# A change to a kernel

A Trainium2 kernel in Tile. Each change is traced through the code before it is run; then its result is given, and at the end why.

## The inputs

From the reference program:

~~~python
D_MODEL = 1024
BATCH = 1
SEQ = 1024
DEPTH = 1
HEAD_DIM = 64
D_ATTN = D_MODEL // 2
D_RWKV = D_MODEL - D_ATTN
D_MIX = D_ATTN + D_RWKV
N_ATTN_HEADS = D_ATTN // HEAD_DIM
N_RWKV_HEADS = D_RWKV // HEAD_DIM
DILATED_BRANCHES = ((128, 1), (512, 4), (2048, 16))
Q_BLOCK = 128
LORA_DECAY = 32
LORA_AAA = 32
LORA_MV = 32
LORA_GATE = 96
D_FF = 4 * D_MODEL
NORM_EPS = 1e-6
GN_EPS = 64e-5
N_SHIFT = 3 * D_RWKV + LORA_DECAY + LORA_AAA + LORA_GATE
N_COLS_FIRST = 3 * D_ATTN + N_SHIFT
N_COLS_REST = N_COLS_FIRST + LORA_MV
kernel_name = "hybrid_dilated_attn_rwkv7_sandwich"
_drawn_inputs = setup_inputs
def setup_inputs(seed: int = 0) -> dict:
    key = jax.random.key(seed)
    ks = iter(jax.random.split(key, 40))
    f32 = jnp.float32
    nrm = lambda shape, scale: jax.random.normal(next(ks), shape, f32) * scale
    gain = lambda shape: 1.0 + nrm(shape, 0.05)
    L1 = DEPTH - 1
    return {
        "x": nrm((BATCH, SEQ, D_MODEL), 1.0),
        "norm_mix_pre": gain((DEPTH, D_MODEL)),
        "norm_mix_post": gain((DEPTH, D_MODEL)),
        "norm_ffn_pre": gain((DEPTH, D_MODEL)),
        "norm_ffn_post": gain((DEPTH, D_MODEL)),
        "w_in_first": nrm((D_MODEL, N_COLS_FIRST), D_MODEL ** -0.5),
        "w_in_rest": nrm((L1, D_MODEL, N_COLS_REST), D_MODEL ** -0.5),
        "mu_shift": jax.random.uniform(next(ks), (DEPTH, N_SHIFT), f32),
        "mu_shift_mv": jax.random.uniform(next(ks), (L1, LORA_MV), f32),
        "attn_out_gain": gain((DEPTH, D_ATTN)),
        "decay_w0": jax.random.uniform(next(ks), (DEPTH, D_RWKV), f32, -5.0, 0.0),
        "decay_up": nrm((DEPTH, LORA_DECAY, D_RWKV), 0.5 * LORA_DECAY ** -0.5),
        "aaa_a0": nrm((DEPTH, D_RWKV), 0.1),
        "aaa_up": nrm((DEPTH, LORA_AAA, D_RWKV), 0.5 * LORA_AAA ** -0.5),
        "mv_v0": nrm((L1, D_RWKV), 0.5),
        "mv_up": nrm((L1, LORA_MV, D_RWKV), 0.5 * LORA_MV ** -0.5),
        "gate_up": nrm((DEPTH, LORA_GATE, D_RWKV), LORA_GATE ** -0.5),
        "k_k": 0.85 + nrm((DEPTH, D_RWKV), 0.1),
        "k_a": 1.0 + nrm((DEPTH, D_RWKV), 0.1),
        "r_k": nrm((DEPTH, N_RWKV_HEADS, HEAD_DIM), 0.1),
        "gn_w": gain((DEPTH, D_RWKV)),
        "gn_b": nrm((DEPTH, D_RWKV), 0.02),
        "w_out": nrm((DEPTH, D_MIX, D_MODEL), D_MIX ** -0.5),
        "w_ffn_up": nrm((DEPTH, D_MODEL, D_FF), D_MODEL ** -0.5),
        "w_ffn_down": nrm((DEPTH, D_FF, D_MODEL), D_FF ** -0.5),
    }
def setup_inputs(seed=0):
    import zlib
    import numpy as np
    out = dict(_drawn_inputs(seed))
    spreads = {}
    factors = {'decay_up': 5.252, 'aaa_a0': 3.836, 'gn_w': 3.302, 'gn_b': 8.0}
    for name, (base, spread) in spreads.items():
        noise = np.random.default_rng([zlib.crc32(name.encode()), seed]).standard_normal(out[name].shape)
        drawn = base * np.exp(spread * noise) if base else spread * noise
        out[name] = __import__('jax').numpy.asarray(drawn.astype(out[name].dtype))
    for name, factor in factors.items():
        out[name] = (out[name] * factor).astype(out[name].dtype)
    return out
~~~

## The kernel

This version passes the check below. Parts that the changes do not touch are left out, as marked.

~~~python
import math
import numpy as np
import concourse.bass as bass
import concourse.tile as tile
from concourse import mybir
F32 = mybir.dt.float32
F32R = mybir.dt.float32r
I32 = mybir.dt.int32
AF = mybir.ActivationFunctionType
OP = mybir.AluOpType
AX = mybir.AxisListType
PSUM = bass.MemoryType.PSUM
DRAM = bass.MemoryType.DRAM
P = 128
S = 1024
D = 1024
# ... lines 17 to 27 left out
PRI = (300, 600, 3500, 2500)
PC_GPRE, PC_GFFN, PC_GATT, PC_MU, PC_MUL = 0, 8, 16, 20, 32
PC_W0, PC_A0, PC_KK, PC_KA, PC_RK, PC_N = 34, 38, 42, 46, 50, 54
CC_ID, CC_BONE, CC_MASK, CC_MK32, CC_MN, CC_N = 0, 128, 130, 258, 322, 386
def hybrid_kernel(tc, x, par, cst, strip, win, wup_lora, gup, gnwb, grow, wout, wup, wdown, out, dbg=None):
    nc = tc.nc
    PE, V, A, G = nc.tensor, nc.vector, nc.scalar, nc.gpsimd
    dbg = dbg or {}
    def mm(o, lhsT, rhs, start=True, stop=True):
        return PE.matmul(o, lhsT, rhs, start=start, stop=stop, skip_group_check=True)
# ... lines 38 to 41 left out
    with (
        tc.tile_pool(name="const", bufs=1) as cp,
        tc.tile_pool(name="stage", bufs=2) as stg,
        tc.tile_pool(name="small", bufs=2) as sm,
        tc.tile_pool(name="psum", bufs=2, space=PSUM) as ps,
        tc.tile_pool(name="dram", bufs=1, space=DRAM) as dp,
    ):
        c = cp.tile([P, CC_N], F32, name="cst")
        pr = cp.tile([P, PC_N], F32, name="par")
        ident = c[:, CC_ID:CC_ID + 128]
        bone = c[:, CC_BONE:CC_BONE + 2]
        mask = c[:, CC_MASK:CC_MASK + 128].rearrange("p (a t) -> p a t", a=2)
        def rsqrt(y, xin, n, nm, tg=""):
            p = xin.shape[0]
            ti = sm.tile([P, 64], I32, name=f"rsi_{nm}", tag="rsi" + tg)[:p, :n]
            m = sm.tile([P, 64], F32, name=f"rsm_{nm}", tag="rsm" + tg)[:p, :n]
            V.tensor_scalar(ti, xin.bitcast(I32), 1, None, op0=OP.logical_shift_right)
            V.tensor_scalar(y.bitcast(I32), ti, -1, MAGIC, op0=OP.mult, op1=OP.add)
            for _ in range(3):
                V.tensor_tensor(m, y, y, OP.mult)
                V.scalar_tensor_tensor(m, m, -0.5, xin, OP.mult, OP.mult)
                V.scalar_tensor_tensor(y, m, 1.5, y, OP.add, OP.mult)
# ... lines 64 to 79 left out
        t_d = dp.tile([2, 512, S], F32, name="t_d")
        zs_d = dp.tile([24, P, S], F32, name="zs_d")
        ar_d = dp.tile([8, P, 2, 4, P], F32, name="ar_d")
        bk_d = dp.tile([8, P, 2, 4, P], F32, name="bk_d")
        v_d = dp.tile([S, 512], F32, name="v_d")
        vc_d = dp.tile([S, 512], F32, name="vc_d")
        n_d = [dp.tile([32, 4160], F32, name=f"n_d{i}") for i in range(2)]
        z_d = [dp.tile([32, 4160], F32, name=f"z_d{i}") for i in range(2)]
        zp_d = dp.tile([8, 64, 2, 4, 2, 64], F32, name="zp_d")
        left = tc.tile_pool(name="hT", bufs=1)
        hpool = left.__enter__()
        hT = hpool.tile([P, 2, KB, S], F32R, name="hT", tag="big")
        ev_ctx = tc.tile_pool(name="ev", bufs=2)
        evp = ev_ctx.__enter__()
        def gcopy(dst, src):
            G.tensor_scalar(dst, src, 1.0, 0.0, op0=OP.mult, op1=OP.add)
        def load_w(src, nm):
            raw = stg.tile([P, KB, P], F32, name=f"wr_{nm}", tag="wr")
            nc.sync.dma_start(raw, src)
            hi = stg.tile([P, KB, P], F32R, name=f"wh_{nm}", tag="wh")
            lo = stg.tile([P, KB, P], F32R, name=f"wl_{nm}", tag="wl")
            A.activation(hi, raw, AF.Copy)
# ... lines 102 to 109 left out
        def proj(nm, blk, evac):
            raw, hi, lo = load_w(wslab(blk), nm)
            G.tensor_tensor(lo, raw, hi.bitcast(F32), OP.subtract)
# ... lines 113 to 116 left out
        mu1 = cp.tile([P, 14], F32, name="mu1")
        zl = l0.tile([P, S], F32, name="zl")
        z2 = l0.tile([32, S + 1], F32, name="z2")
        with tc.tile_pool(name="xin", bufs=1, side="right") as xp:
# ... lines 121 to 129 left out
            def norm_x(t):
                xt, tt = xs[t], slice(t * P, (t + 1) * P)
                sq = xp.tile([P, D], mybir.dt.bfloat16, name=f"xsq{t}", tag="sq")
                A.activation(sq, xt, AF.Square, accum_out=ss[:, t:t + 1])
# ... lines 134 to 141 left out
                for q in range(2):
# ... lines 143 to 148 left out
                    A.activation(hT[:, 0, qs, tt], pt, AF.Copy)
                    V.tensor_tensor(hT[:, 1, qs, tt], pt, hT[:, 0, qs, tt].bitcast(F32), OP.subtract)
            def shift_evac(dst, pz, hf, mu, mu_1, carry):
                o = hf * 512
                A.activation(dst[:, o:o + 512], pz, AF.Copy, scale=mu_1)
                if hf == 0:
                    V.tensor_scalar(carry, pz[:, 511:512], mu, None, op0=OP.mult)
                else:
                    V.tensor_tensor(dst[:, o:o + 1], dst[:, o:o + 1], carry, OP.add)
                V.scalar_tensor_tensor(dst[:, o + 1:o + 512], pz[:, 0:511], mu, dst[:, o + 1:o + 512], OP.mult, OP.add)
# ... lines 159 to 161 left out
            for hf in range(2):
                pg = ps.tile([P, 512], F32, name=f"gp{hf}", tag="z")
                mm(pg, one, gpre[0:1, hf * 512:hf * 512 + 512])
# ... lines 165 to 167 left out
            G.tensor_tensor(lo1, raw1, hi1.bitcast(F32), OP.subtract)
            load_x(2)
            load_x(3)
            nc.sync.dma_start(pr, par)
# ... lines 172 to 174 left out
            V.tensor_tensor(hi2[:, :, 32:64], raw2[:, :, 32:64], hi2[:, :, 0:32].bitcast(F32), OP.subtract)
# ... lines 176 to 178 left out
            V.tensor_scalar(mu1, pr[:, PC_MU:PC_MU + 14], -1.0, 1.0, op0=OP.mult, op1=OP.add)
            cl = sm.tile([P, 1], F32, name="carl", tag="carry")
            V.memset(z2[:, 0:1], 0.0)
            def low1(hf):
                shift_evac(zl, proj_mm("L1", hf, hi1, lo1), hf, pr[:, PC_MUL:PC_MUL + 1], mu1[:, 12:13], cl)
            def low2(hf):
                pz = ps.tile([P, 512], F32, name=f"z_L2_{hf}", tag="z")
                ts = slice(hf * 512, hf * 512 + 512)
                for k in range(KB):
                    for q in range(2):
                        mm(pz, hi2[:, k, :], hT[:, q, k, ts], k == 0 and q == 0, k == KB - 1 and q == 1)
                zt = xp.tile([32, 512], F32, name=f"zt{hf}", tag="zt")
                A.activation(zt, pz[32:64, :], AF.Copy)
                V.tensor_tensor(z2[:, 1 + hf * 512:513 + hf * 512], pz[0:32, :], zt, OP.add)
# ... lines 193 to 199 left out
            shift_evac(zl, pz, 0, pr[:, PC_MUL:PC_MUL + 1], mu1[:, 12:13], cl)
# ... lines 201 to 205 left out
            scanm = l0.tile([P, S], F32, name="scanm")
            G.memset(scanm, 1.0)
            G.memset(scanm[:, 0:S:64], 0.0)
# ... lines 209 to 222 left out
            V.tensor_tensor(LU[64:128], lur[64:128], luh[64:128].bitcast(F32), OP.subtract)
            V.tensor_tensor(gl, gr, gh.bitcast(F32), OP.subtract)
            zero = l0.tile([P, 520], F32, name="zero")
            G.memset(zero, 0.0)
            for i in range(2):
                for q in range(2):
                    nc.sync.dma_start(z_d[i][16 * q:16 * q + 16].rearrange("p (a b) -> (p a) b", b=520), zero)
            low1(1)
            TW = l0.tile([P, S], F32R, name="TW")
            TA = l0.tile([P, S], F32R, name="TA")
            th = l0.tile([32, S], F32, name="th")
            xa0 = l0.tile([32, S], F32, name="xa0")
            A.activation(th, zl[0:32], AF.Tanh)
            V.tensor_copy(xa0, zl[32:64])
            for dst, src in ((TW, th), (TA, xa0)):
                for r in (0, 64):
                    A.activation(dst[r:r + 32], src, AF.Copy)
                for r in (32, 96):
                    V.tensor_tensor(dst[r:r + 32], src, dst[0:32].bitcast(F32), OP.subtract)
            low2(1)
        w0h = cp.tile([P, 8], F32, name="w0h")
        V.tensor_scalar(w0h, pr[:, PC_W0:PC_W0 + 8], 0.5, None, op0=OP.mult)
        ka2 = cp.tile([P, 8], F32, name="ka2")
        V.tensor_scalar(ka2[:, 0:4], pr[:, PC_KA:PC_KA + 4], 0.5, None, op0=OP.mult)
        V.tensor_scalar(ka2[:, 4:8], pr[:, PC_KA:PC_KA + 4], -0.5, 1.0, op0=OP.mult, op1=OP.add)
        maskn = c[:, CC_MN:CC_MN + 64]
        mk32 = cp.tile([P, 64], I32, name="mk32")
        V.tensor_copy(mk32, c[:, CC_MK32:CC_MK32 + 64])
# ... lines 251 to 256 stand in the diff
                    for hf in range(2):
                        pw = ps.tile([P, 512], F32, name=f"pw_{b}_{q}_{hf}", tag="w")
                        mm(pw, LU[:, q, b * P:(b + 1) * P], T_[:, hf * 512:hf * 512 + 512])
                        A.activation(tl2[:, hf * 512:hf * 512 + 512], pw, AF.Tanh, scale=0.5, bias=w0h[:, 4 * q + b:4 * q + b + 1])
                    if q == 0:
                        G.tensor_scalar(tl2, tl2, 1.0, 1.0, op0=OP.mult, op1=OP.add)
                        cm = lp.tile([P, S], F32, name=f"cm{b}", tag="cm")
# ... lines 264 to 283 stand in the diff
                mm3(pg, sgh[:, tt], sgl[:, tt], gh, gl, True, True)
# ... lines 285 to 291 stand in the diff
        def d_blk(d):
            v = d[0:32]
            return bass.AP(tensor=v.tensor, offset=v.offset, ap=[[1040, P], [64, 16], [1, 16]])
        R = {}
        own = (slice(0, 64), slice(64, 128))
        lo, hi = own
        fl = lambda ap: ap.rearrange("p a t -> p (a t)")
        c8 = lambda ap: ap.rearrange("p (c t) -> p c t", t=64)
        bc = lambda ap, n: ap.unsqueeze(2).to_broadcast([ap.shape[0], ap.shape[1], n])
        def t5(name, tag, bufs=1):
# ... lines 302 to 327 stand in the diff
                V.tensor_copy(c8(nb), bc(n2[:, 8 * f:8 * f + 8], 64))
                for t in range(4):
                    PE.transpose(pn[f][:, t * P:(t + 1) * P], nb[:, t * P:(t + 1) * P], ident)
            AB = []
            for f in range(2):
                k_, cum, tha, r_ = T[f]
                Pt = R["p"].tile([P, 8, 65], F32, name=f"P{p}_{f}", tag="P")
                G.memset(Pt[:, :, 0:1], 1.0)
                A.activation(Pt[:, :, 1:65], c8(cum), AF.Exp, scale=-DECAY)
                A.activation(cum, cum, AF.Exp, scale=DECAY)
                for h in range(2):
# ... lines 339 to 362 stand in the diff
                    for h in range(2):
                        mm(pN[own[h], cc], bk[own[h], cc, 0, :], ar[own[h], cc, 0, :])
                V.tensor_tensor(N[:, 8 * f:8 * f + 8], pN, maskn.unsqueeze(1).to_broadcast([P, 8, 64]), OP.mult)
# ... lines 366 to 380 stand in the diff
            G.memset(Zt, 0.0)
            Zf, Gf = fl(Zt), fl(Gt)
            G.memset(Zf[:, 0:256:17], 1.0)
            V.tensor_copy(Zf[:, 1:255:17], Gf[:, 1:255:17])
            tmp = R["p"].tile([P, 256], F32, name=f"tmp{p}", tag="tmp")
            for i in range(13, -1, -1):
                nj, nk = 14 - i, 15 - i
                t = tmp[:, :nj * nk].rearrange("p (j k) -> p j k", j=nj)
                V.tensor_tensor(t, Gt[:, i, i + 1:].unsqueeze(1).to_broadcast([P, nj, nk]),
# ... lines 390 to 401 stand in the diff
                for cc in range(8):
                    for h in (0, 64):
                        mm(pu[h:h + 64, cc], N[h:h + 64, 8 * f + cc], X[h:h + 64, 8 * f + cc])
                A.activation(W[:, fs], pu, AF.Copy)
            yield 2.4, 1.5
            for f in range(2):
                fs = slice(8 * f, 8 * f + 8)
                pu = bank(f"qu2_{p}_{f}", "bc"[f])
                for cc in range(8):
                    for h in (0, 64):
                        mm(pu[h:h + 64, cc], W[h:h + 64, 8 * f + cc], Z[h:h + 64, 8 * f + cc])
                V.copy_predicated(Z[:, fs], mk32.unsqueeze(1).to_broadcast([P, 8, 64]), pu)
            V.transpose(fl(X), fl(Z))
            yield 2.4, 4.0
            pu = bank(f"qu3_{p}", "b", (P, 16, 32))
            for cc in range(16):
                for h in (0, 64):
                    mm(pu[h + 32:h + 64, cc], N[h:h + 32, cc, 32:64], X[h:h + 32, cc, 0:32])
            for h in (0, 64):
                A.activation(W[h + 32:h + 64, :, 0:32], pu[h + 32:h + 64], AF.Copy)
            yield 1.4, 1.8
            pu = bank(f"qu4_{p}", "c", (P, 16, 32))
            for cc in range(16):
                for h in (0, 64):
                    mm(pu[h:h + 32, cc], W[h + 32:h + 64, cc, 0:32], Z[h + 32:h + 64, cc, 32:64])
            for h in (0, 64):
                A.activation(Z[h:h + 32, :, 32:64], pu[h:h + 32], AF.Copy)
            for h in range(2):
                for c_ in range(2):
                    nc.sync.dma_start(zp_d[:, :, c_, p, h, :].rearrange("n r m -> r n m"), Z[own[h], c_::2])
            yield 1.4, 5.0
        def unit_ab(n, st):
            sm2 = lambda t: t.rearrange("p s m -> p (s m)")
            ar = R["p"].tile([P, 2, 4, 2, 64], F32, name=f"AR{n}", tag="AR")
            k3 = R["p"].tile([P, 2, 4, 2, 64], F32, name=f"K3{n}", tag="K3")
            fm = lambda t: t.rearrange("p c q s m -> p (c q s m)")
            nc.sync.dma_start(fm(ar), ar_d[n].rearrange("n c q m -> n (c q m)"))
# ... lines 439 to 446 stand in the diff
                    for h in range(2):
                        mm(pp[h][:, q], sm2(k3[own[h], c_, q]), sm2(ar[own[h], c_, q]))
                for h in range(2):
                    V.tensor_tensor(T1[:, c_, :, h], pp[h], mask.unsqueeze(1).to_broadcast([P, 4, 2, 64]), OP.mult)
                if c_ == 0:
                    pt = [bank(f"ptk{h}_{n}", "ab"[h]) for h in range(2)]
                    for cq in range(8):
                        for h in range(2):
                            PE.transpose(pt[h][:, cq], sm2(k3[own[h], cq // 4, cq % 4]), ident[own[h], own[h]])
                    for h in range(2):
                        A.activation(T2[:, :, :, h, 0, :].rearrange("p c q m -> p (c q) m"), pt[h], AF.Copy)
                    yield 1.7, 2.5
            flat = lambda t: t.rearrange("p c q h s m -> p (c q h) s m")
            A.activation(flat(T2[lo])[:, :, 1, :], flat(T1[lo])[:, :, 1, :], AF.Copy)
# ... lines 461 to 476 stand in the diff
                tt = slice(n * P + 64 * c_, n * P + 64 * c_ + 64)
                nc.sync.dma_start(fl(VU[hi, c_]), vc_d[tt, :])
            for c_ in range(2):
                O = bank(f"O{n}_{c_}", "c")
                for i in range(8):
                    for s_ in range(2):
                        mm(O[own[s_], i], T1[:, c_, i // 2, i % 2, s_, :], HV[:, c_, i], i == 0, False)
                Rt = R["p"].tile([64, 8, 64], F32, name=f"Rt{n}_{c_}", tag="Rt", bufs=2)
                A.activation(Rt, O[lo], AF.Copy)
                HX = R["p"].tile([64, 8, 64], F32, name=f"HX{n}_{c_}", tag="HX")
                G.tensor_tensor(HX, HV[lo, c_], Rt, OP.subtract)
                yield 1.2, 1.3
                U = bank(f"U{n}_{c_}", "y", (P, 4, 2, 64))
                for i in range(8):
                    mm(U[own[i % 2], i // 2, 0], Zp[:, 8 * c_ + i], Rt[:, i])
                for h in range(2):
                    A.activation(VU[lo, c_, h::2], U[own[h], :, 0], AF.Copy, scale=-0.5)
                yield 0.6, 1.6
                for i in range(8):
                    for s_ in range(2):
                        mm(O[own[s_], i], T2[:, c_, i // 2, i % 2, s_, :], VU[:, c_, i], False, True)
                A.activation(c8(Y)[own[c_]], O[hi], AF.Copy)
                if n < 7 or c_ == 0:
                    dst = HV[lo, 1] if c_ == 0 else HVs[n + 1][lo, 0]
                    V.tensor_tensor(HX, O[lo], HX, OP.add)
                    V.tensor_tensor(dst, HX, bc(R["PcL"][:, 2 * n + c_].rearrange("p q h -> p (q h)"), 64), OP.mult)
                if c_ == 0:
                    yield 1.2, 3.0
            ts = slice(n * P, (n + 1) * P)
            ysq = t5(f"ysq{n}", "ysq")
            A.activation(ysq, Y, AF.Square)
            vr = sm.tile([P, 8], F32, name=f"vr{n}", tag="vr")
            rs = sm.tile([P, 8], F32, name=f"rs{n}", tag="rs")
            V.tensor_reduce(vr, c8(ysq), axis=AX.X, op=OP.add)
            V.tensor_scalar(vr, vr, 1.0 / DH, GN_EPS, op0=OP.mult, op1=OP.add)
            rsqrt(rs, vr, 8, f"gn{n}", "g")
            bv, gg = t5(f"bv{n}", "bv"), t5(f"gg{n}", "gg")
            nc.sync.dma_start(bv, v_d[ts, :])
            nc.sync.dma_start(gg, g_d[ts, :])
            V.tensor_tensor(c8(bv), c8(bv), bc(R["BON"][:, n].rearrange("p q h -> p (q h)"), 64), OP.mult)
            G.tensor_tensor(bv, bv, R["gwb"][:, 1], OP.add)
            V.tensor_tensor(c8(Y), c8(Y), bc(rs, 64), OP.mult)
            G.tensor_tensor(Y, Y, R["gwb"][:, 0], OP.mult)
            V.tensor_tensor(Y, Y, bv, OP.add)
            G.tensor_tensor(Y, Y, gg, OP.mult)
            nc.sync.dma_start(r_d[ts, :], Y)
            yield 1.2, 3.0
        def new_HV(n):
            HV = R["p"].tile([P, 2, 8, 64], F32, name=f"HV{n}", tag="HV", bufs=2)
            for c_ in range(2):
                tt = slice(n * P + 64 * c_, n * P + 64 * c_ + 64)
                nc.sync.dma_start(fl(HV[hi, c_]), vc_d[tt, :])
            return HV
        def v_out(p, hf, zt_):
            pv = bank(f"pv{p}_{hf}", "y")
            for t in range(4):
                PE.transpose(fl(pv[:, 2 * t:2 * t + 2]), zt_[:, t * P:(t + 1) * P], ident)
            mv = sm.tile([P, 8], F32, name=f"mv{p}_{hf}", tag="mv")
            V.tensor_reduce(mv, pv, axis=AX.X, op=OP.add)
# ... lines 536 to 538 left out
            A.activation(c8(vt), pv, AF.Copy)
            V.tensor_tensor(c8(vc), pv, bc(mv, 64), OP.subtract)
            for d, src in ((v_d, vt), (vc_d, vc)):
                nc.sync.dma_start(d[hf * 512:hf * 512 + 512, p * P:(p + 1) * P].rearrange("(t q) m -> q t m", q=P),
                                  src.rearrange("p (t m) -> p t m", t=4))
        def proj_spill(nm, i, shift):
            last = [None]
            def ev(hf, pz):
                zt_ = evp.tile([P, 512], F32, name=f"ev_{nm}_{hf}", tag="ev", bufs=3)
                if shift:
# ... lines 549 to 554 left out
                    A.activation(zb[:, 1:513], pz, AF.Copy, scale=pr[:, PC_MU + i:PC_MU + i + 1])
                    A.activation(zt_, pz, AF.Copy, scale=mu1[:, i:i + 1])
                    G.tensor_tensor(zt_, zt_, zb[:, 0:512], OP.add)
                else:
                    A.activation(zt_, pz, AF.Copy)
                if 8 <= i < 12:
                    v_out(i - 8, hf, zt_)
                else:
                    nc.sync.dma_start(zs_d[i, :, hf * 512:hf * 512 + 512], zt_)
            return ev
        def slabs(todo, done):
            nxt = None
            while todo:
                nm, i, shift = todo.pop(0)
                raw, hi_, lo_ = nxt or load_w(wslab(2 + i), nm)
                if not nxt:
                    G.tensor_tensor(lo_, raw, hi_.bitcast(F32), OP.subtract)
                nxt = None
                if todo:
                    nxt = load_w(wslab(2 + todo[0][1]), todo[0][0])
                    G.tensor_tensor(nxt[2], nxt[0], nxt[1].bitcast(F32), OP.subtract)
                ev = proj_spill(nm, i, shift)
                for hf in range(2):
                    pz = ps.tile([P, 512], F32, name=f"z_{nm}_{hf}", tag="z")
# ... lines 579 to 589 stand in the diff
            z = slabs(todo, zdone)
            jobs = list(jobs)
            while jobs or live:
                for nm in zdone:
                    done.setdefault(nm, now)
                for j in list(jobs):
                    if all(x in done for x in j[2]):
                        jobs.remove(j)
                        live.append([max([done[x] for x in j[2]] + [0.0]) + j[3], j, None])
                live.sort(key=lambda e: order[e[1][0]])
                for e in live:
                    if e[0] <= now:
                        if e[2] is None:
                            e[2] = e[1][1]()
                        with tc.high_priority(offset=e[1][4]):
                            got = next(e[2], None)
                        if got is None:
                            done[e[1][0]] = now
                            live.remove(e)
# ... lines 609 to 614 stand in the diff
                    now = now + step if step is not None else min(e[0] for e in live)
            return z
        def open_units():
            lp_ctx.__exit__(None, None, None)
            l0_ctx.__exit__(None, None, None)
            R["ctx"] = tc.tile_pool(name="rwkv", bufs=1, side="right")
            R["p"] = R["ctx"].__enter__()
            R["PcL"] = R["p"].tile([64, 16, 4, 2], F32, name="PcL")
            R["BON"] = R["p"].tile([P, 8, 4, 2], F32, name="BON")
            R["gwb"] = R["p"].tile([P, 2, 512], F32, name="gwb")
            for q in range(2):
                nc.sync.dma_start(R["gwb"][:, q], gnwb[q:q + 1, :].to_broadcast([P, 512]))
            R["TR"] = [R["p"].tile([P, 2, 4, 2, 2, 64], F32, name=f"TR{i}") for i in range(2)]
            for i in range(2):
                G.memset(R["TR"][i][hi].rearrange("p c q h s m -> p (c q h) s m")[:, :, 1, :], 0.0)
            yield 0.0, 0.0
# ... lines 631 to 645 stand in the diff
        R["ctx"].__exit__(None, None, None)
        ev_ctx.__exit__(None, None, None)
        ev_ctx = tc.tile_pool(name="ev2", bufs=2)
        evp = ev_ctx.__enter__()
        w2_ctx = tc.tile_pool(name="w2", bufs=4, side="right")
        w2p = w2_ctx.__enter__()
        at_ctx = tc.tile_pool(name="attn", bufs=2, side="right")
        ap_ = at_ctx.__enter__()
        stripT = ap_.tile([P, S], F32, name="stripT", bufs=1)
        nc.sync.dma_start(stripT, strip)
        def attn_pair(p):
            QS, KH, KL = [], [], []
            for h in range(2):
                qr = ap_.tile([P, S], F32, name=f"qr{p}_{h}", tag="raw")
                for d in range(2):
                    nc.sync.dma_start(qr[own[d]], zs_d[12 + p, h * 64:h * 64 + 64, :])
                qs = ap_.tile([P, S], F32R, name=f"qs{p}_{h}", tag="qs")
                G.tensor_scalar(qs, qr, -0.125, 0.0, op0=OP.mult, op1=OP.add)
                V.scalar_tensor_tensor(qs[64:128], qr[64:128], -0.125, qs[64:128].bitcast(F32), OP.mult, OP.subtract)
                QS.append(qs)
            for h in range(2):
                kr = ap_.tile([P, S], F32, name=f"kr{p}_{h}", tag="raw")
                for d in range(2):
                    nc.sync.dma_start(kr[own[d]], zs_d[16 + p, h * 64:h * 64 + 64, :])
                kh = ap_.tile([P, S], F32R, name=f"kh{p}_{h}", tag="kh")
                kl = ap_.tile([P, S], F32R, name=f"kl{p}_{h}", tag="kl")
                gcopy(kh, kr)
                V.tensor_tensor(kl, kr, kh.bitcast(F32), OP.subtract)
                KH.append(kh)
                KL.append(kl)
            vT = ap_.tile([P, S], F32, name=f"vT{p}", tag="raw")
            nc.sync.dma_start(vT, zs_d[20 + p])
            Vt = ap_.tile([P, 8, P], F32, name=f"Vt{p}", tag="Vt", bufs=1)
            for q in range(2):
# ... lines 680 to 682 left out
                A.activation(Vt[:, 4 * q:4 * q + 4, :], pt, AF.Copy)
            den = sm.tile([P, 8, 2], F32, name=f"den{p}", tag="den")
            rden = sm.tile([P, 8, 2], F32, name=f"rden{p}", tag="rden")
            pend = []
            def av(po, i, ii, PTs):
                for j in range(i + 1):
                    for h in range(2):
                        mm(po[own[h], ii], Vt[:, j, h * 64:h * 64 + 64], PTs[h][:, j], j == 0, j == i)
            for qg in range(2):
                po = ps.tile([P, 4, P], F32, name=f"po{p}_{qg}", tag="b", bufs=1)
                for ii in range(4):
# ... lines 694 to 696 left out
                    for h in range(2):
                        Sx = ap_.tile([P, S], F32, name=f"S{p}_{i}_{h}", tag="Sx", bufs=3)
                        mn = sm.tile([P, 2], F32, name=f"mn{p}_{i}_{h}", tag="mn", bufs=4)
                        nbk = 1 if w <= 512 else 2
                        for k in range(nbk):
                            lo, hi = 512 * k, min(w, 512 * k + 512)
                            pS = ps.tile([P, 512], F32, name=f"pS{p}_{i}_{h}_{k}", tag="w")
                            for q in range(2):
                                mm(pS[:, :hi - lo], QS[h][:, i * P:(i + 1) * P], (KH, KL)[q][h][:, lo:hi], q == 0, q == 1)
                            so = S - w + lo
                            V.tensor_tensor_reduce(Sx[:, lo:hi], pS[:, :hi - lo], stripT[:, so:so + hi - lo], 1.0,
                                                   3e38 if k == 0 else mn[:, 0:1], OP.add, OP.min,
                                                   accum_out=mn[:, k:k + 1])
                        A.activation(Sx[:, :w], Sx[:, :w], AF.Exp, scale=-1.0, bias=mn[:, nbk - 1:nbk],
                                     accum_out=den[:, i, h:h + 1])
                        PT = ap_.tile([P, 8, P], F32, name=f"PT{p}_{i}_{h}", tag="PT", bufs=4)
                        for k in range(nbk):
# ... lines 714 to 717 left out
                            if k == 0:
                                A.activation(PT[:, 0:nb_], pt[:, 0:nb_], AF.Copy)
                            else:
                                V.tensor_copy(PT[:, 4:4 + nb_], pt[:, 0:nb_])
                        PTs.append(PT)
                    pend.append((i, ii, PTs))
                    if ii > 0:
                        av(po, *pend.pop(0))
                av(po, *pend.pop(0))
                oT = ap_.tile([P, 4, P], F32, name=f"oT{p}_{qg}", tag="oT", bufs=1)
                A.activation(oT, po, AF.Copy)
# ... lines 729 to 738 left out
        def load_wo(k, pool, tag):
            raw = stg.tile([P, D], F32, name=f"wo{k}", tag="wr")
            nc.sync.dma_start(raw, wout[k * P:(k + 1) * P, :])
            w = WO[k] = pool.tile([P, 2, D], F32R, name=f"WO{k}", tag=tag, bufs=4)
            if k < 4:
                ga = pr[:, PC_GATT + k:PC_GATT + k + 1]
                A.activation(w[:, 0], raw, AF.Copy, scale=ga)
                V.scalar_tensor_tensor(w[:, 1], raw, ga, w[:, 0].bitcast(F32), OP.mult, OP.subtract)
            else:
                A.activation(w[:, 0], raw, AF.Copy)
                G.tensor_tensor(w[:, 1], raw, w[:, 0].bitcast(F32), OP.subtract)
        for p in range(3):
            with tc.high_priority(offset=PRI[3]):
# ... lines 752 to 760 left out
        if "R" in dbg:
            nc.sync.dma_start(dbg["R"], r_d)
# ... lines 763 to 772 left out
        def half_t(t, m, g, tag):
# ... lines 774 to 776 left out
            mx = stg.tile([P, 2, 4, P], F32R, name=f"mx{g}{t}", tag="wh" if g == "r" else "wl")
            A.activation(mx[:, 0], pt, AF.Copy)
            V.tensor_tensor(mx[:, 1], pt, mx[:, 0].bitcast(F32), OP.subtract)
# ... lines 780 to 784 left out
        def half_a(t, tag):
# ... lines 786 to 789 left out
            A.activation(ja, m, AF.Square, accum_out=s_)
            V.tensor_scalar(s_, s_, 1.0 / 512, NORM_EPS, op0=OP.mult, op1=OP.add)
            rsqrt(sa[:, 1, t:t + 1], s_, 1, f"a{t}", "wa")
# ... lines 793 to 800 left out
        def mix_x1(t, pm, y=None):
# ... lines 802 to 804 left out
            st = sm.tile([P, 8], F32, name=f"st{t}", tag="st", bufs=4)
            jm = mp.tile([P, 512], BF, name=f"jm{t}", tag="jm", bufs=1)
            if y is None:
                y = mp.tile([P, D], F32, name=f"y{t}", tag="y")
                src = pm
            else:
                src = [y[:, n * 512:n * 512 + 512] for n in range(2)]
                for n in range(2):
                    V.tensor_tensor(src[n], src[n], pm[n], OP.add)
# ... lines 814 to 896 left out
        with tc.tile_pool(name="ffn", bufs=1) as fp:
# ... lines 898 to 900 left out
            for fb in range(NFB):
# ... lines 902 to 917 left out
                    wr = stg.tile([P, D], F32, name=f"wd{cb}", tag="wr")
# ... lines 919 to 923 left out
                for t in range(8):
                    tt = slice(t * P, (t + 1) * P)
                    for n in range(2):
# ... lines 927 to 934 left out
                        if fb == NFB - 1:
                            if n == 0:
                                xt = stg.tile([P, D], F32, name=f"xf{t}", tag="wr")
                                nc.sync.dma_start(xt, x_d[tt, :])
                                st = sm.tile([P, 8], F32, name=f"sf{t}", tag="st", bufs=4)
# ... lines 940 to 998 left out
def kernel(**inputs):
# ... lines 1000 to 1004 left out
    for name in _INS:
        a = np.ascontiguousarray(t[name])
        arrays[f"in_{name}_dram"] = a
        args.append(nc.dram_tensor(f"in_{name}_dram", a.shape, mybir.dt.from_np(a.dtype), kind="ExternalInput").ap())
    args.append(nc.dram_tensor("out_0_dram", (S, D), F32, kind="ExternalOutput").ap())
# ... lines 1010 to 1013 left out
~~~

## The check

Each version is built for the chip and then run in the instruction-level simulator with its race detector on. The run must end, and the outputs must be finite and agree with the reference within bounds. A version can fail by a data race, a semaphore race, a deadlock, NaN or inf, wrong values, a read of memory that it has not written, or a refusal by the build. The simulator fills memory that was never written with NaN and refuses most reads of bytes that still belong to an earlier tile. Tile gives a tile its slot at its first write; tiles of one tag take their slots in the order in which the code first writes them, while other ready work may be reordered; a deadlock over slots is found when the kernel is built.

## Change 1, to the kernel above

~~~diff
--- before.py
+++ after.py
@@ -251,6 +251,18 @@
         lp_ctx = tc.tile_pool(name="lora", bufs=1, side="right")
         lp = lp_ctx.__enter__()
         def lora():
+            sg = lp.tile([P, S], F32, name="sg")
+            V.memset(sg[32:64], 0.0)
+            V.tensor_scalar(sg[0:32], z2[:, 1:], mu1[0:32, 13:14], None, op0=OP.mult)
+            V.scalar_tensor_tensor(sg[0:32], z2[:, 0:S], pr[0:32, PC_MUL + 1:PC_MUL + 2], sg[0:32], OP.mult, OP.add)
+            A.activation(sg[0:32], sg[0:32], AF.Tanh, scale=0.5)
+            A.activation(sg[64:128], zl[64:128], AF.Tanh, scale=0.5)
+            V.tensor_scalar(sg[0:32], sg[0:32], 0.5, 0.5, op0=OP.mult, op1=OP.add)
+            V.tensor_scalar(sg[64:128], sg[64:128], 0.5, 0.5, op0=OP.mult, op1=OP.add)
+            sgh = lp.tile([P, S], F32R, name="sgh")
+            sgl = lp.tile([P, S], F32R, name="sgl")
+            A.activation(sgh, sg, AF.Copy)
+            V.tensor_tensor(sgl, sg, sgh.bitcast(F32), OP.subtract)
             for b in range(4):
                 for q, T_ in ((0, TW), (1, TA)):
                     tl2 = lp.tile([P, S], F32, name=f"tl{b}_{q}", tag="tl2", bufs=2)
@@ -264,20 +276,7 @@
                         V.tensor_tensor_scan(cm, scanm, tl2, 0.0, OP.mult, OP.add)
                         tl2 = cm
                     nc.sync.dma_start(t_d[q, b * P:(b + 1) * P, :], tl2)
-                    yield 0.5, 2.2
-            sg = lp.tile([P, S], F32, name="sg")
-            V.memset(sg[32:64], 0.0)
-            V.tensor_scalar(sg[0:32], z2[:, 1:], mu1[0:32, 13:14], None, op0=OP.mult)
-            V.scalar_tensor_tensor(sg[0:32], z2[:, 0:S], pr[0:32, PC_MUL + 1:PC_MUL + 2], sg[0:32], OP.mult, OP.add)
-            A.activation(sg[0:32], sg[0:32], AF.Tanh, scale=0.5)
-            A.activation(sg[64:128], zl[64:128], AF.Tanh, scale=0.5)
-            V.tensor_scalar(sg[0:32], sg[0:32], 0.5, 0.5, op0=OP.mult, op1=OP.add)
-            V.tensor_scalar(sg[64:128], sg[64:128], 0.5, 0.5, op0=OP.mult, op1=OP.add)
-            sgh = lp.tile([P, S], F32R, name="sgh")
-            sgl = lp.tile([P, S], F32R, name="sgl")
-            A.activation(sgh, sg, AF.Copy)
-            V.tensor_tensor(sgl, sg, sgh.bitcast(F32), OP.subtract)
-            yield 0.0, 6.0
+                    yield 0.5, 1.5
             for t in range(8):
                 pg = ps.tile([P, 512], F32, name=f"g{t}", tag="w")
                 tt = slice(t * P, (t + 1) * P)
@@ -285,7 +284,7 @@
                 go = lp.tile([P, 512], F32, name=f"go{t}", tag="go", bufs=2)
                 A.activation(go, pg, AF.Copy)
                 nc.scalar.dma_start(g_d[t * P:(t + 1) * P, :], go)
-                yield 0.7, 1.0
+                yield 0.7, 0.7
         def d_full(d, h):
             v = d[h * 16:h * 16 + 16]
             return bass.AP(tensor=v.tensor, offset=v.offset, ap=[[64, 64], [4160, 16], [1, 64]])
@@ -302,26 +301,32 @@
             return R["p"].tile([P, 512], F32, name=name, tag=tag, bufs=bufs)
         def bank(name, tag, shape=(P, 8, 64), bufs=1):
             return ps.tile(list(shape), F32, name=name, tag=tag, bufs=bufs)
+        def norms(p):
+            pst = bank(f"pst{p}", "a", (P, 512))
+            Ks[p] = []
+            for f in range(2):
+                k_ = t5(f"kz{p}_{f}", "Y", 2)
+                nc.sync.dma_start(k_, zs_d[4 + p, :, 512 * f:512 * f + 512])
+                Ks[p].append(k_)
+                sq = t5(f"sq{p}_{f}", "Rt", 2)
+                A.activation(sq, k_, AF.Square, scale=pr[:, PC_KK + p:PC_KK + p + 1])
+                for t in range(4):
+                    mm(pst[:, 8 * f + 2 * t:8 * f + 2 * t + 2], sq[:, t * P:(t + 1) * P], bone)
+            n1 = sm.tile([P, 16], F32, name=f"n1_{p}", tag="n1")
+            n2 = N2[p] = sm.tile([P, 16], F32, name=f"n2_{p}", tag="n2")
+            V.tensor_scalar(n1, pst[:, 0:16], 1e-24, None, op0=OP.max)
+            rsqrt(n2, n1, 16, f"kk{p}", "k")
+            yield 2.0, 4.0
         def pre_pair(p):
             col = lambda base: pr[:, base + p:base + p + 1]
             bs, hv = slice(p * P, (p + 1) * P), (slice(0, 512), slice(512, 1024))
-            PcL, BON = R["PcL"], R["BON"]
+            PcL, BON, n2 = R["PcL"], R["BON"], N2.pop(p)
             T = []
-            pst = bank(f"pst{p}", "a", (P, 512))
             for f in range(2):
                 t = R["p"].tile([P, 4, 512], F32, name=f"in{p}_{f}", tag="T1", bufs=2)
-                T.append([t[:, i] for i in range(4)])
-                for d, src in zip(T[f], (zs_d[4 + p, :, hv[f]], t_d[0, bs, hv[f]], t_d[1, bs, hv[f]], zs_d[p, :, hv[f]])):
+                T.append([Ks[p][f]] + [t[:, i] for i in range(3)])
+                for d, src in zip(T[f][1:], (t_d[0, bs, hv[f]], t_d[1, bs, hv[f]], zs_d[p, :, hv[f]])):
                     nc.sync.dma_start(d, src)
-                sq = t5(f"sq{p}_{f}", ("bv", "ysq")[f])
-                A.activation(sq, T[f][0], AF.Square, scale=col(PC_KK))
-                for t in range(4):
-                    mm(pst[:, 8 * f + 2 * t:8 * f + 2 * t + 2], sq[:, t * P:(t + 1) * P], bone)
-            n1 = sm.tile([P, 16], F32, name=f"n1_{p}", tag="n1")
-            n2 = sm.tile([P, 16], F32, name=f"n2_{p}", tag="n2")
-            V.tensor_scalar(n1, pst[:, 0:16], 1e-24, None, op0=OP.max)
-            rsqrt(n2, n1, 16, f"kk{p}", "k")
-            yield 2.0, 6.0
             pn = [bank(f"pn{p}_{f}", "bc"[f], (P, 512)) for f in range(2)]
             for f in range(2):
                 nb = t5(f"nb{p}_{f}", ("bv", "ysq")[f])
@@ -339,24 +344,15 @@
                     gcopy(PcL[:, 8 * f:8 * f + 8, p, h], Pt[own[h], :, 64])
                 kk = t5(f"kk{p}_{f}", "gg")
                 V.scalar_tensor_tensor(kk, k_, col(PC_KK), pn[f], OP.mult, OP.mult)
-                km = t5(f"km{p}_{f}", ("bv", "ysq")[f])
-                A.activation(km, tha, AF.Identity, scale=ka2[:, p:p + 1], bias=ka2[:, 4 + p:5 + p])
-                V.tensor_tensor(km, km, k_, OP.mult)
                 ar = R["p"].tile([P, 8, 2, 64], F32, name=f"ar{p}_{f}", tag="HV", bufs=2)
                 bk = R["p"].tile([P, 8, 2, 64], F32, name=f"bk{p}_{f}", tag=("AR", "K3")[f])
                 AB.append((ar, bk))
                 V.tensor_tensor(ar[:, :, 0, :], c8(kk), Pt[:, :, 0:64], OP.mult)
-                V.scalar_tensor_tensor(tha, tha, 1.0, kk, OP.add, OP.mult)
-                V.tensor_tensor(bk[:, :, 0, :], c8(tha), c8(cum), OP.mult)
                 G.tensor_tensor(ar[:, :, 1, :], c8(r_), Pt[:, :, 1:65], OP.mult)
-                V.scalar_tensor_tensor(r_, r_, col(PC_RK), km, OP.mult, OP.mult)
-                V.tensor_tensor(bk[:, :, 1, :], c8(km), c8(cum), OP.mult)
-                for d, src in ((ar_d, ar), (bk_d, bk)):
-                    for c_ in range(2):
-                        nc.sync.dma_start(d[4 * f:4 * f + 4, :, c_, p, :].rearrange("t n m -> n t m"),
-                                          src[:, c_::2].rearrange("p t s m -> p t (s m)"))
-            yield 0.9, 10.0
-            N = R["p"].tile([P, 16, 64], F32, name=f"N{p}", tag="N")
+                V.scalar_tensor_tensor(kk, tha, 1.0, kk, OP.add, OP.mult)
+                V.tensor_tensor(bk[:, :, 0, :], c8(kk), c8(cum), OP.mult)
+            yield 0.9, 8.0
+            N = R["p"].tile([P, 16, 64], F32, name=f"N{p}", tag="N", bufs=2)
             for f, (ar, bk) in enumerate(AB):
                 pN = bank(f"pN{p}_{f}", "w", bufs=2)
                 for cc in range(8):
@@ -366,15 +362,28 @@
             for h in range(2):
                 nc.sync.dma_start(d_full(n_d[p % 2], h), N[own[h]])
             Ns[p] = N
-            yield 2.6, 1.0
+            for f in range(2):
+                k_, cum, tha, r_ = T[f]
+                ar, bk = AB[f]
+                km = t5(f"km{p}_{f}", ("bv", "ysq")[f])
+                A.activation(km, tha, AF.Identity, scale=ka2[:, p:p + 1], bias=ka2[:, 4 + p:5 + p])
+                V.tensor_tensor(km, km, k_, OP.mult)
+                V.tensor_tensor(bk[:, :, 1, :], c8(km), c8(cum), OP.mult)
+                V.scalar_tensor_tensor(r_, r_, col(PC_RK), km, OP.mult, OP.mult)
+                for d, src in ((ar_d, ar), (bk_d, bk)):
+                    for c_ in range(2):
+                        nc.sync.dma_start(d[4 * f:4 * f + 4, :, c_, p, :].rearrange("t n m -> n t m"),
+                                          src[:, c_::2].rearrange("p t s m -> p t (s m)"))
+            Ks.pop(p)
+            yield 2.6, 6.0, f"N{p}"
             pb = bank(f"pb{p}", "a", (P, 512))
             for f in range(2):
                 for t in range(4):
                     mm(pb[:, 8 * f + 2 * t:8 * f + 2 * t + 2], T[f][3][:, t * P:(t + 1) * P], bone)
             V.tensor_copy(BON[:, :, p, :], pb[:, 0:16].rearrange("p (t h) -> p t h", h=2))
-            yield 1.8, 3.0
-        def inverse(p):
-            N, nd, zd = Ns.pop(p), n_d[p % 2], z_d[p % 2]
+            yield 1.8, 0.0
+        def subst(p):
+            nd, zd = n_d[p % 2], z_d[p % 2]
             Gt = R["p"].tile([P, 16, 16], F32, name=f"G{p}", tag="G")
             nc.sync.dma_start(Gt, d_blk(nd))
             Zt = R["p"].tile([P, 16, 16], F32, name=f"Zt{p}", tag="Zt")
@@ -390,12 +399,15 @@
                                 Zt[:, i + 1:, i + 2:].rearrange("p k j -> p j k"), OP.mult)
                 V.tensor_reduce(Zt[:, i, i + 2:], t, axis=AX.X, op=OP.add)
             nc.sync.dma_start(d_blk(zd), Zt)
+            yield 0.0, 18.0
+        def merge(p):
+            N, zd = Ns.pop(p), z_d[p % 2]
             t16 = lambda nm, tag, bufs=1: R["p"].tile([P, 16, 64], F32, name=f"{nm}{p}", tag=tag, bufs=bufs)
             Z, X, W = t16("Z", "Z"), t16("X", "VU"), t16("W", "Zq", 2)
             for h in range(2):
                 nc.sync.dma_start(Z[own[h]], d_full(zd, h))
             V.transpose(fl(X), fl(Z))
-            yield 0.0, 26.0
+            yield 0.0, 4.0
             for f in range(2):
                 fs = slice(8 * f, 8 * f + 8)
                 pu = bank(f"qu1_{p}_{f}", "bc"[f])
@@ -439,8 +451,6 @@
             nc.sync.dma_start(fm(k3), bk_d[n].rearrange("n c q m -> n (c q m)"))
             T1 = R["p"].tile([P, 2, 4, 2, 2, 64], F32, name=f"T1_{n}", tag="T1", bufs=2)
             T2 = R["TR"][n % 2]
-            Zp = R["p"].tile([64, 16, 64], F32, name=f"Zp{n}", tag="Zq", bufs=2)
-            nc.sync.dma_start(fl(Zp), zp_d[n].rearrange("r c q h m -> r (c q h m)"))
             for c_ in range(2):
                 pp = [bank(f"p{h}_{n}_{c_}", "w", (P, 4, 2, 64), 2) for h in range(2)]
                 for q in range(4):
@@ -461,16 +471,20 @@
             for h in range(2):
                 nc.sync.dma_start(T1[lo, :, :, h].rearrange("p c q s m -> p (c q) (s m)"),
                                   ar_d[n, own[h]].rearrange("n c q m -> n (c q) m"))
-            st[n] = (T1, T2, Zp)
+            st[n] = (T1, T2)
             yield 0.9, 6.0
         def unit_c(n, st, HVs):
-            T1, T2, Zp = st.pop(n)
+            T1, T2 = st.pop(n)
             if n == 0:
                 HVs[0] = new_HV(0)
                 G.memset(HVs[0][lo, 0], 0.0)
-            if n < 7:
-                HVs[n + 1] = new_HV(n + 1)
-            HV = HVs.pop(n)
+            for m in range(n, min(n + 2, 8)):
+                if m not in HVs:
+                    HVs[m] = new_HV(m)
+                if m not in Zps:
+                    Zps[m] = R["p"].tile([64, 16, 64], F32, name=f"Zp{m}", tag="Zq", bufs=2)
+                    nc.sync.dma_start(fl(Zps[m]), zp_d[m].rearrange("r c q h m -> r (c q h m)"))
+            HV, Zp = HVs.pop(n), Zps.pop(n)
             VU = R["p"].tile([P, 2, 8, 64], F32, name=f"VU{n}", tag="VU")
             Y = t5(f"Y{n}", "Y", 2)
             for c_ in range(2):
@@ -579,11 +593,10 @@
                     ts = slice(hf * 512, hf * 512 + 512)
                     for k in range(KB):
                         mm3(pz, hi_[:, k, :], lo_[:, k, :], hT[:, 0, k, ts], hT[:, 1, k, ts], k == 0, k == KB - 1)
-                        if k % 3 == 1:
-                            yield 2.0 if k > 1 else 1.4
+                        yield 0.7
                     ev(hf, pz)
                 done.add(nm)
-                yield 0.7
+                yield 0.0
         def drive(todo, jobs):
             now, done, live = 0.0, {}, []
             zdone = set()
@@ -609,6 +622,8 @@
                         else:
                             now += got[0]
                             e[0] = now + got[1]
+                            if len(got) > 2:
+                                done[got[2]] = now
                         break
                 else:
                     step = next(z, None)
@@ -631,15 +646,17 @@
         todo = [(f"{n}{p}", 4 * j + p, True) for p in range(4) for j, n in ((1, "k"), (0, "r"))]
         todo += [(f"v{p}", 8 + p, True) for p in range(4)]
         todo += [(f"{n}{p}", 12 + 4 * j + p, False) for p in range(4) for j, n in ((0, "aq"), (1, "ak"), (2, "av"))]
-        st, HVs, Ns = {}, {}, {}
+        st, HVs, Zps, Ns, Ks, N2 = {}, {}, {}, {}, {}, {}
         jobs = [("lora", lora, [], 8.0, 0), ("open", open_units, ["lora"], 0.0, 0)]
         for p in range(4):
-            jobs.append((f"pre{p}", lambda p=p: pre_pair(p), ["open", f"k{p}", f"r{p}"] + ([f"pre{p - 1}"] if p else []), 6.0 if p == 0 else 3.0, PRI[0]))
+            jobs.append((f"norm{p}", lambda p=p: norms(p), ["open", f"k{p}"] + ([f"N{p - 1}"] if p else []), 5.0, PRI[0]))
+            jobs.append((f"pre{p}", lambda p=p: pre_pair(p), [f"norm{p}", f"r{p}"] + ([f"pre{p - 1}"] if p else []), 0.0, PRI[0]))
         for p in range(4):
-            jobs.append((f"inv{p}", lambda p=p: inverse(p), [f"pre{p}"] + ([f"inv{p - 1}"] if p else []), 0.0, PRI[1]))
+            jobs.append((f"sub{p}", lambda p=p: subst(p), [f"N{p}"] + ([f"sub{p - 1}"] if p else []) + ([f"mrg{p - 2}"] if p > 1 else []), 0.0, PRI[1]))
+            jobs.append((f"mrg{p}", lambda p=p: merge(p), [f"sub{p}"] + ([f"mrg{p - 1}"] if p else []), 0.0, PRI[1]))
         for n in range(8):
-            jobs.append((f"ab{n}", lambda n=n: unit_ab(n, st), ["inv3"] if n == 0 else [f"c{n - 2}"] if n > 1 else ["ab0"], 3.0 if n == 0 else 0.0, PRI[1]))
-            jobs.append((f"c{n}", lambda n=n: unit_c(n, st, HVs), [f"ab{n}"] + [f"v{p}" for p in range(4)] + ([f"c{n - 1}"] if n else []), 4.0 if n == 0 else 0.0, PRI[2]))
+            jobs.append((f"ab{n}", lambda n=n: unit_ab(n, st), ["pre3"] if n == 0 else [f"c{n - 2}"] if n > 1 else ["ab0"], 3.0 if n == 0 else 0.0, PRI[1]))
+            jobs.append((f"c{n}", lambda n=n: unit_c(n, st, HVs), [f"ab{n}", "mrg3"] + [f"v{p}" for p in range(4)] + ([f"c{n - 1}"] if n else []), 4.0 if n == 0 else 0.0, PRI[2]))
         order = {j[0]: i for i, j in enumerate(jobs)}
         with tc.manual_schedule(engines={mybir.EngineType.PE}):
             rest = drive(todo, jobs)
~~~

### Trace

1. Hunks in order.
 - Hunk 1-2, `lora`: the `sg`/`sgh`/`sgl` block moves ahead of the `b`,`q` loop; yields change from 2.2 to 1.5, and `yield 0.0, 6.0` goes.
 - Hunk 3: the second number of the gate loop's yield becomes 0.7.
 - Hunk 4: new `norms(p)`: tags `Y`, `Rt`, bank `a`, tiles `n1`, `n2`. `pre_pair` takes `k_` from `Ks`, and `T1` tiles now hold three loads.
 - Hunk 5: `kk` is overwritten instead of `tha`; `km` moves; tag `N` gets `bufs=2`.
 - Hunk 6: `km`, `bk[..1..]`, `r_` and the spill DMAs follow the `N` store; the yield publishes `N{p}`. `inverse` becomes `subst`.
 - Hunk 7: `merge` starts with the `z_d` read.
 - Hunks 8-9: `Zp` (tag `Zq`) moves from `unit_ab` to `unit_c`, prefetched through `Zps`.
 - Hunks 10-11: finer slab yields; `done[got[2]] = now`.
 - Hunk 12: new dictionaries and job graph.

2. `lora`. `sg` rows 0:32 come from `z2`, 64:128 from `zl`, 32:64 from the memset, so all 128 rows exist before `A.activation(sgh, sg, AF.Copy)`. Both `z2` and `zl` were completed by `low1(1)` and `low2(1)`, which are written earlier. The gate matmuls still follow the split. No tile changes pool or count, and `open` still waits on `lora` before `l0` closes. Closed by `("open", open_units, ["lora"], ...)`.

3. `norms`, first trip p=0. `kz0_0` and `kz0_1` take the two `Y` slots, loaded from `zs_d[4]`. Is that slab written? Job `norm0` needs `k0`, and `done.add(nm)` follows both `ev(hf, pz)` calls. `todo` gives `k0` index 4·1+0=4, so the address agrees. `sq` uses `Rt` with two slots of 2048 bytes, the same as `Rt{n}_{c_}` in `unit_c` ([64,8,64] F32). `pst` columns 8f+2t to 8f+2t+2 fill 0:16 for f=0,1 and t=0..3, exactly what `pst[:, 0:16]` reads. Each matmul is a one-shot group: `first_mm` clears bits and not data (the Trainium skill, "PSUM — Partial Sum Buffer"), so earlier columns survive.

4. Trip p=1: `kz1_f` needs the slots of `kz0_f`. Could a reader of `kz0` be written later than `kz1`'s first write? `norm1` needs `N0`, published by the yield after the segment with `V.tensor_tensor(km, km, k_, OP.mult)`, the last read of `k_`. The later `pb` step reads only `T[f][3]`. So every reader precedes, and the slot wait points backwards.

5. Bank `a`. `norm1` can enter at N0+5 and pre0's `pb0` at N0+6, so the order may be `pst1`, `pb0`. `pst1` is freed by the `n1` maximum in the same segment; `pb0` by `V.tensor_copy(BON...)` in its own segment. Neither holds the bank over a yield, so either order drains. `n2` has two slots in `sm`: `n2_0` was read at pre0's opening, before `N0`. `rsqrt` scratch is used up within the segment.

6. `pre_pair` operands. `T[f]` is `[kz, t0, t1, t2]` for `k_, cum, tha, r_`, with sources `t_d[0]`, `t_d[1]`, `zs_d[p]`: the old order. `pre{p}` needs `r{p}` and, through `norm`/`open`, `lora`. Column 3 of `t` is unwritten, and no line reads it.

7. Values. `kk` feeds `ar[:, :, 0, :]` first, then becomes (tha+1)·kk, which feeds `bk[:, :, 0, :]`. Previously the same product was put in `tha`, after `km` had read it. Now `tha` stays intact and `km` reads it later. `cum` is still exp(DECAY·cum) when `bk[:, :, 1, :]` is made, and `ar[:, :, 1, :]` read plain `r_` before `r_` is scaled. The same numbers result. Is `bk[..1..]` read before being written? pN's matmuls read index 0 only; the spill DMAs come after both halves. `km` reuses `bv`/`ysq` after `nb`, whose transposes were consumed earlier. All operands are SBUF or PSUM on V and A; G ops touch SBUF only.

8. `n_d[p % 2]`: could N2's store overwrite N0 before `sub0` is written? `sub0` is ready on `N0`. `norm1` alone adds 5 after N0, then 2.0+4.0, 0.9+8.0 and 2.6: N1 is at least N0+22.5, N2 at least N0+45. `sub0` is emitted at about N0. For p=3, `sub1` needs `N1` and sub0's end (about N0+18), so it is emitted at about N1, against N3 at least N1+45. The reads are written first, and Tile orders each overwrite after them.

9. Tag `N`, two slots: N2 reuses N0's. merge0's last read of `N` is in `qu3`, at about N0+18+4+3.9+6.4=N0+32; N2's evacuation is emitted near N0+42. For N3: `mrg1` starts after sub1 ends (N1+18) and after mrg0 ends (about N0+43, that is about N1+20), and its `qu3` comes about 14.3 later, near N1+35, against about N1+42. Contention moves these, but slab work for `k`,`r` (two slabs of 16×0.7) also spreads the pairs. Were the order to flip, would PE stall? The waiter is V on a `w` bank, while `merge` uses `b`/`c`, so a cycle would still need another `w` user in between. Not shown to fail.

10. `z_d`: `sub{p}` carries `mrg{p - 2}`, so the write of `z_d[p%2]` follows merge(p-2)'s read. `sub1` beside merge0 uses parity 1 and tags `G`, `Zt`, `tmp`, disjoint from `Z`, `VU`, `Zq`. `merge(p)` follows `sub{p}`, so its DRAM read follows the diagonal write.

11. Banks `b`,`c`: `pn`, `qu1..qu4` and `ptk` are each allocated and read out before their segment's yield. `O` lives over yields in `c`, but `c0` needs `mrg3`, and through `ab0` needs `pre3`; afterwards `ab` uses only `w`,`a`,`b`. `v_out` and `U` share `y`; `c0` needs every `v{p}`.

12. `ab0` now starts on `pre3` alone. It reads `ar_d`, `bk_d`, stored by all four pairs before `pre3` ends, and uses `AR`, `K3`, `T1`, all free of pre tiles by then. It may overlap merge3, but `zp_d` is no longer read in it.

13. `unit_c`, n=0: `HVs[0]` is made, then `Zps[0]`, `HVs[1]`, `Zps[1]`; pop 0. `Zq` has two slots, last used by `W`, finished since `mrg3` precedes. n=1: `HVs[2]` and `Zps[2]` wait on c0's last readers, already written. n=7: `range(7, 8)`, both present; `HVs[n + 1]` is guarded by `n < 7`. `st` holds pairs and `T1, T2 = st.pop(n)` matches.

14. `drive`: `len(got) > 2` records `N{p}`. `yield 0.0` gives step 0.0, not None, so the loop advances. All dependencies name jobs, slabs or `N{p}`; the graph has no cycle.

15. Space: `N` grows by 4096 bytes. Rwkv visible tiles: fixed 4864+16384; `T1` 16384; `Y`,`Rt` 8192; `bv`,`ysq`,`gg` 6144; `P` 2080; `HV` 8192; `AR`,`K3` 8192; `N` 8192; `G`,`Zt`,`tmp` 3072; `Z`,`VU` 8192; `Zq` 8192; `HX` 2048: 100128. With `hT` 65536 and stage 24576 this is 190240; `ev` adds 6144, visible const tiles 2136. That is 198520 against about 212992 usable (the Trainium skill, "SBUF — State Buffer"). `zb`, small tiles and hidden const tiles must fit in 14472; two `zb` buffers (4104) and about 5000 of small tiles would leave some room. The total is not fully printed, so this stays a risk.

16. Weighing: no wrong value, unwritten read or slot cycle was found. The riskiest new access is the refill of `kz` in tag `Y` while the previous pair is unfinished; it is closed by publishing `N{p}` after the `km` product. Remaining doubt is space and the timing margin of tag `N`. The forecast is a pass.

Verdict before the run: it passes the check (chance of passing: 83 in 100).

### Result

The version passed the check. It also gave the right result on a Trainium2 chip.

## Why change 1 passed

A near version deadlocked:

~~~text
DeadlockException: Deadlock detected!
Tile gg1_3595 (needed by I-3597, InstDMACopy from kernel.py::527) is waiting for a slot of tag 'gg' of pool 'rwkv' (bufs=1); all of that tag's slots are held by gg0_3340.
Tile wh_aq0_2946 (needed by I-2948, InstActivation from kernel.py::101) is waiting for a slot of tag 'wh' of pool 'stage' (bufs=2); all of that tag's slots are held by wh_v2_2456, wh_v3_2777.
Tile W3_2771 (needed by I-2823, InstActivation from kernel.py::417) is waiting for a slot of tag 'Zq' of pool 'rwkv' (bufs=2); all of that tag's slots are held by Zp0_2472, Zp1_2691.
[cut]
~~~

From that version to this one (the hunks that bear on the fault; one other is left out):

~~~diff
--- before.py
+++ after.py
@@ -452,6 +452,4 @@
             T1 = R["p"].tile([P, 2, 4, 2, 2, 64], F32, name=f"T1_{n}", tag="T1", bufs=2)
             T2 = R["TR"][n % 2]
-            Zp = R["p"].tile([64, 16, 64], F32, name=f"Zp{n}", tag="Zq", bufs=2)
-            nc.sync.dma_start(fl(Zp), zp_d[n].rearrange("r c q h m -> r (c q h m)"))
             for c_ in range(2):
                 pp = [bank(f"p{h}_{n}_{c_}", "w", (P, 4, 2, 64), 2) for h in range(2)]
@@ -474,14 +472,18 @@
                 nc.sync.dma_start(T1[lo, :, :, h].rearrange("p c q s m -> p (c q) (s m)"),
                                   ar_d[n, own[h]].rearrange("n c q m -> n (c q) m"))
-            st[n] = (T1, T2, Zp)
+            st[n] = (T1, T2)
             yield 0.9, 6.0
         def unit_c(n, st, HVs):
-            T1, T2, Zp = st.pop(n)
+            T1, T2 = st.pop(n)
             if n == 0:
                 HVs[0] = new_HV(0)
                 G.memset(HVs[0][lo, 0], 0.0)
-            if n < 7:
-                HVs[n + 1] = new_HV(n + 1)
-            HV = HVs.pop(n)
+            for m in range(n, min(n + 2, 8)):
+                if m not in HVs:
+                    HVs[m] = new_HV(m)
+                if m not in Zps:
+                    Zps[m] = R["p"].tile([64, 16, 64], F32, name=f"Zp{m}", tag="Zq", bufs=2)
+                    nc.sync.dma_start(fl(Zps[m]), zp_d[m].rearrange("r c q h m -> r (c q h m)"))
+            HV, Zp = HVs.pop(n), Zps.pop(n)
             VU = R["p"].tile([P, 2, 8, 64], F32, name=f"VU{n}", tag="VU")
             Y = t5(f"Y{n}", "Y", 2)
@@ -646,5 +647,5 @@
         todo += [(f"v{p}", 8 + p, True) for p in range(4)]
         todo += [(f"{n}{p}", 12 + 4 * j + p, False) for p in range(4) for j, n in ((0, "aq"), (1, "ak"), (2, "av"))]
-        st, HVs, Ns, Ks, N2 = {}, {}, {}, {}, {}
+        st, HVs, Zps, Ns, Ks, N2 = {}, {}, {}, {}, {}, {}
         jobs = [("lora", lora, [], 8.0, 0), ("open", open_units, ["lora"], 0.0, 0)]
         for p in range(4):
~~~

The place most easily broken is tag `Zq`, with two slots shared by `W` in `merge` and `Zp`. Change 1 lets `ab0` start on `["pre3"]`, where the old kernel waited for `inv3`, which protected the `Zp` load in `unit_ab`.

The near version kept that load in `unit_ab`, so `ab0` and `ab1` could claim both slots ahead of `W3`. Its message says so: `W3_2771` waits while `Zq` is held by `Zp0_2472` and `Zp1_2691`. `Zp0` is freed only after its matmul into `U` in `unit_c`, and `c0` depends on `mrg3`. That read is therefore written after merge 3, and PE is under `tc.manual_schedule`, so merge 3's later matmuls, which need `W3`, likely stand ahead of it. The waits on `gg` and `wh` are likely downstream.

This version claims `Zps[m]` in `unit_c`, whose job lists `"mrg3"`. Every `W` is then first written before any `Zp`, and the `zp_d` reads follow all four pairs' stores. The rule that tiles of one tag are first written in code order decides the case. The near load, placed before merge 3's `zp_d` store, would also have read incomplete data; not run, since the build stopped first.

The trace in hindsight. The forecast was right. Step 13 decided it: "`Zq` has two slots, last used by `W`, finished since `mrg3` precedes". Step 12 added that `ab0` may overlap merge 3 but no longer reads `zp_d`. The final weighing instead named the `kz` refill as the riskiest access; the near run points to `Zq`.

Step 9 is slightly off: "mrg0 ends (about N0+43, that is about N1+20)". The yields give 18+4+3.9+6.4+3.2+6.4 = 41.9, so about N1+19.4; its conclusion stands. Its timing margin for tag `N` was a nominal estimate, and step 15 guessed at unprinted tiles. The pass settles both doubts for this build: space sufficed, and no slot deadlock arose.

To carry over. When a job's start dependency is loosened, list every tile it claims from a tag shared with the job it no longer waits for, and check that the claim still comes after that job's last first-write in the tag, unless the tile is read out before its segment's yield.
